# A change to a kernel

A Trainium2 kernel in raw Bass. Each change is traced through the code before it is run; then its result is given, and at the end why.

## The inputs

From the reference program:

~~~python
D_MODEL = 1024
BATCH = 1
SEQ = 256
DEPTH = 1
HEAD_DIM = 64
ATTN_HEADS = 8
ATTN_WIDTH = ATTN_HEADS * HEAD_DIM
ROPE_DIM = HEAD_DIM // 4
ROPE_THETA = 500000.0
DILATED_PATTERNS = ((128, 1), (512, 4), (2048, 16))
HG_HEADS = 4
HG_EXPAND = 128
HG_VDIM = 128
HG_KDIM = HG_HEADS * HG_EXPAND
HG_WIDTH = HG_HEADS * HG_VDIM
HG_CHUNK = 64
MIX_WIDTH = ATTN_WIDTH + HG_WIDTH
IN_SIZES = (ATTN_WIDTH, ATTN_WIDTH, ATTN_WIDTH, HG_KDIM, HG_KDIM, HG_WIDTH, HG_WIDTH)
IN_COLS = sum(IN_SIZES)
D_FF = 2816
EPS = 1e-6
NEG_INF = -1e30
DEPTH_2 = 2
CHUNK = 64
D_A = D_MODEL // 2
S5_H = 16
S5_G = D_A // S5_H
S5_P = 64
DT_MIN = 1e-3
DT_MAX = 1e-1
D_B = D_MODEL - D_A
POOL_WINDOWS = (2, 4, 8, 16)
POOL_GROUPS = len(POOL_WINDOWS)
POOL_C = D_B // POOL_GROUPS
SB_HEADS = 16
SB_HEAD_DIM = D_MODEL // SB_HEADS
SB_BLOCK = 128
N_EXPERTS = 16
N_EXPERT_GROUPS = 4
EXPERTS_PER_GROUP = N_EXPERTS // N_EXPERT_GROUPS
TOP_K = 2
D_EXPERT = 512
PLE_DIM = 256
LN_EPS = 1e-5
F32 = jnp.float32
def setup_inputs(seed=0):
    out = dict(first_inputs(seed))
    for name, value in second_inputs(seed + 1).items():
        if name != "x":
            out[name + "_2"] = value
    return out
def setup_inputs(seed=0):
    import zlib
    import numpy as np
    out = dict(_drawn_inputs(seed))
    spreads = {}
    factors = {'q_norm': 3.985,
     'k_norm': 4.227,
     's5_lambda_re_2': 64.0,
     's5_b_re_2': 3.438,
     'ffn2_norm': 3.438,
     's5_b_im_2': 6.584,
     's5_c_re_2': 2.778,
     's5_c_im_2': 3.234,
     'ln_ffn_g_2': 2.814,
     'ln_ffn_b_2': 2.954}
    for name, (base, spread) in spreads.items():
        noise = np.random.default_rng([zlib.crc32(name.encode()), seed]).standard_normal(out[name].shape)
        drawn = base * np.exp(spread * noise) if base else spread * noise
        out[name] = jnp.asarray(drawn.astype(out[name].dtype))
    for name, factor in factors.items():
        out[name] = (out[name] * factor).astype(out[name].dtype)
    return out
~~~

## The kernel

This version passes the check below. Parts that the changes do not touch are left out, as marked.

~~~python
from contextlib import ExitStack, nullcontext
import math
import numpy as np
import concourse.bass as bass
from concourse import mybir
from concourse.alu_op_type import AluOpType as ALU
F32 = mybir.dt.float32
I32 = mybir.dt.int32
F32R = mybir.dt.float32r
ACT = mybir.ActivationFunctionType
AX = mybir.AxisListType.X
T = 256
# ... lines 13 to 27 left out
    at, out = 0, {}
# ... lines 29 to 35 left out
class Signal:
# ... lines 37 to 44 left out
    def mark(self, *key, by=1):
        self.line.n += by
        self.value[key] = self.line.n
        return self.line.sem, by
    def at(self, *key):
        return self.line.sem, self.value.get(key, 1)
    def now(self):
        return self.line.sem, self.line.n
class Counting:
    def __getattr__(self, name):
        return self
    def __call__(self, *args, **kw):
        return self
    def __lt__(self, other):
        return self
    def __enter__(self):
        return self
    def __exit__(self, *args):
        return False
def build(nc, a):
    ctx = ExitStack()
    with ctx:
        base = -(-nc.sbuf_base // 512) * 512
        mem = [0]
        def place(name, at, cols, dt=F32):
            return nc.alloc_sbuf_tensor_at(name, [128, cols], dt, offset=base + 4 * at)[:, :]
        def sb(name, cols, dt=F32):
            at = mem[0]
            mem[0] += -(-cols // 16) * 16
            return place(name, at, cols, dt)
        ring = sb("ring", (RING + SPLIT) * SCOLS)
        halves = place("halves", mem[0] - (RING + SPLIT) * SCOLS, (RING + SPLIT) * SCOLS, F32R)
        xs_at = mem[0]
        Xs = sb("Xs", 2048)
        XN = sb("XN", 2048)
# ... lines 80 to 85 stand in the diff
        PR = sb("PR", pn)
        CO = sb("CO", cn)
        SM = sb("SM", 704)
        flag = sb("flag", 16, I32)[:, 0:1]
        rwh, rwl = sb("rwh", 240, F32R), sb("rwl", 240, F32R)
        identr = sb("identr", 128, F32R)
        rest = -(-mem[0] // 128) * 128
        rest_cols = (nc.sbuf_usable_end - base) // 4 - rest
        FB = 9728
        HS, HF = place("HS", rest + FB, 1024), place("HF", rest + FB + 1024, 1024)
        HTh, HTl = place("HTh", rest + FB + 2048, 1024, F32R), place("HTl", rest + FB + 3072, 1024, F32R)
        TMP = place("TMP", rest + FB + 4096, 2048)
        n_phase = [0]
        def phase(start=0):
            n_phase[0] += 1
            at, tag = [start], f"p{n_phase[0]}_"
            def carve(cols, dt=F32):
                at[0] += cols
                assert at[0] <= rest_cols, (at, rest_cols)
                return place(f"{tag}{at[0]}", rest + at[0] - cols, cols, dt)
            carve.at = at
            return carve
        banks = [ctx.enter_context(nc.psum_tensor(f"pb{i}", [128, 512], F32)) for i in range(8)]
        def sem(name):
            return ctx.enter_context(nc.semaphore(name))
        lines = []
        def line(name):
            lines.append(Line(sem(name)))
            return lines[-1]
        def signal(name, on=None):
            return Signal(on or line(name))
# ... lines 117 to 125 left out
        XT3 = [x.rearrange("p (k t) -> p k t", k=8) for x in (XTh, XTl)]
# ... lines 127 to 132 left out
        def mm(e, out, l, r, start, stop, **kw):
            return e.matmul(out, l, r, start=start, stop=stop, **kw)
        def mm3(e, out, l, r, start, stop):
            mm(e, out, l[0], r[0], start, False)
            mm(e, out, l[0], r[1], False, False)
            return mm(e, out, l[1], r[0], False, stop)
        def both(x, f):
            return [f(y) for y in x]
# ... lines 141 to 170 left out
        for i in range(2):
# ... lines 172 to 181 left out
            first = len(plan)
            for p in range(9):
                for n in range(2):
                    if p < 8:
                        for half in range(2):
                            for x in (2 * p, 2 * p + 1):
                                plan_one((("moe", i), "w13", x, n, half), a["moe_w13"][i, x, n, half])
# ... lines 189 to 191 left out
            whole.update(range(first, len(plan)))
# ... lines 193 to 212 left out
        high, low, used = signal("w_high"), signal("w_low"), signal("w_used")
        extra = [place(f"extra{i}", at, SCOLS) for i, at in enumerate((xt_at, xt_at + 2048, rest + 11520, rest + 13568, rest + 15744, rest + 17792))]
# ... lines 215 to 225 left out
        def act_split(e, c, upto):
            for n in range(c.split, min(upto + 1, len(plan))):
                if n not in whole:
                    e.wait_ge(land[home[n]], landed[n])
                    if high_gone[n] >= 0:
                        e.wait_ge(*used.at(high_gone[n]))
                    e.copy(split_of(n)[0], raw_of(n)).then_inc(*high.mark(n))
                c.split = n + 1
        def dve_split(e, c, upto):
            for n in range(c.split, min(upto + 1, len(plan))):
                if n not in whole:
                    h, l = split_of(n)
                    e.wait_ge(*high.at(n))
                    e.tensor_tensor(l, raw_of(n), h.bitcast(F32), ALU.subtract).then_inc(*low.mark(n))
                c.split = n + 1
        def weights(e, key, **view):
            n = index[key]
            e.wait_ge(*low.at(n))
# ... lines 244 to 249 left out
        def sp_stream(e):
            for n, src in enumerate(plan):
                if gone[n] >= 0:
                    e.wait_ge(*used.at(gone[n]))
# ... lines 254 to 267 left out
        def dve_rms(e, c, key, add):
            for t in range(2):
# ... lines 270 to 276 left out
                e.wait_ge(*c.chain.now())
# ... lines 278 to 281 left out
                e.wait_ge(*c.chain.now())
# ... lines 283 to 285 left out
        def act_root(e, key, between=None):
# ... lines 287 to 292 left out
        def pe_turn(e, key, src3, ready, between=None, into=(4, 5, 6, 7)):
            for t in range(2):
                if t and between:
                    between()
                for kp in range(4):
                    if kp % 2 == 0:
                        e.wait_ge(*ready(t, kp // 2))
# ... lines 300 to 304 left out
        def act_xt(e, key, weight, into=(4, 5, 6, 7)):
            for kp in range(4):
                P = banks[into[kp]]
                e.wait_ge(*turned.at(key, kp))
                if weight is None:
                    e.copy(XTh[:, kp * 512:kp * 512 + 512], P[:, :]).then_inc(*xt_high.mark(key, kp, 0))
                else:
                    for k in range(2):
                        i = 2 * kp + k
                        e.activation(XT3[0][:, i, :], P[:, k * 256:k * 256 + 256], ACT.Copy,
                                     scale=weight[:, i:i + 1]).then_inc(*xt_high.mark(key, kp, k))
        def dve_xt(e, key, weight, into=(4, 5, 6, 7)):
            for kp in range(4):
                P = banks[into[kp]]
                if weight is None:
                    f = slice(kp * 512, kp * 512 + 512)
                    e.wait_ge(*xt_high.at(key, kp, 0))
                    e.tensor_tensor(XTl[:, f], P[:, :], XTh[:, f].bitcast(F32), ALU.subtract).then_inc(*xt_low.mark(key, kp))
                else:
                    e.wait_ge(*xt_high.at(key, kp, 1))
                    for k in range(2):
                        i = 2 * kp + k
                        r = e.scalar_tensor_tensor(XT3[1][:, i, :], P[:, k * 256:k * 256 + 256], weight[:, i:i + 1],
                                                   XT3[0][:, i, :].bitcast(F32), ALU.mult, ALU.subtract)
                    r.then_inc(*xt_low.mark(key, kp))
        acc_half, acc_part = signal("acc_half"), signal("acc_part")
        def dve_add(e, key, t, h, ready, scale_x, scale_acc, first=0):
            e.wait_ge(*ready)
            x, P = X3[:, t, h * 512:h * 512 + 512], banks[first + 2 * t + h][:, :]
            if scale_x is None:
                i = e.scalar_tensor_tensor(x, P, scale_acc, x, ALU.mult, ALU.add)
            else:
                i = e.scalar_tensor_tensor(x, x, scale_x, P, ALU.mult, ALU.add)
            i.then_inc(*x_new.mark(key, t, h))
            e.wait_ge(*x_new.now())
        def acc_done(name, last, t, h):
            return used.at(last) if t and h else acc_part.at(name, t, h)
        def pe_finish(e, name, keys, lhs, n, ready=None, first=0):
            blk = [index[key] for key in keys]
            W = [both(split_of(b), lambda x: x.rearrange("p (c n) -> p c n", c=2)) for b in blk]
            for t, h in ((0, 0), (0, 1), (1, 0), (1, 1)):
                for j in range(len(keys)):
                    if t == 0 and h == 0:
                        e.wait_ge(*low.at(blk[j]))
                        if ready:
                            e.wait_ge(*ready(j))
                    for c in range(2):
                        k = n - 2 * len(keys) + 2 * j + c
                        i = mm3(e, banks[first + 2 * t + h][:, :], both(lhs(k), lambda x: x[:, t * 128:t * 128 + 128]),
                                both(W[j], lambda x: x[:, c, h * 512:h * 512 + 512]), False, k == n - 1)
                    if t and h:
                        i.then_inc(*used.mark(blk[j]))
                if not (t and h):
                    i.then_inc(*acc_part.mark(name, t, h))
        class FFN:
            def __init__(self, key, tag, groups, lag, HT):
                self.key, self.groups, self.lag, self.slots = key, groups, lag, 2 * lag + 2
# ... lines 362 to 385 stand in the diff
                for c in range(2):
                    n = 2 * g + c
                    for t in range(2):
                        for h in range(2):
                            i = mm3(e, banks[2 * t + h][:, :], both(f.hT, lambda x: x[:, n % f.slots, t * 128:t * 128 + 128]),
                                    both(W, lambda x: x[:, c, h * 512:h * 512 + 512]), n == 0, False)
                i.then_inc(*used.mark(blk))
            for g in range(f.groups):
                up(2 * g)
                up(2 * g + 1)
                if f.lag <= g < f.groups - 1:
                    down(g - f.lag)
            g = f.groups - 2
            pe_finish(e, f.key, [(f.key, "w2", g), (f.key, "w2", g + 1)], lambda n: both(f.hT, lambda x: x[:, n % f.slots, :]),
                      2 * f.groups, lambda j: f.h_low.at(f.key, 2 * (g + j) + 1))
        def act_ffn(e, c, f, aside):
            for g in range(f.groups):
                if g in aside:
# ... lines 404 to 413 stand in the diff
                    e.copy(f.hT[0][:, n % f.slots, :], HF[:, s:s + 256]).then_inc(*f.h_high.mark(f.key, n))
                    act_split(e, c, blk + SPLIT)
                if f.lag <= g < f.groups - 1:
                    act_split(e, c, index[f.key, "w2", g - f.lag] + SPLIT)
        def dve_ffn(e, c, f, aside):
            for g in range(f.groups):
                if g in aside:
                    aside[g]()
# ... lines 422 to 429 stand in the diff
                    dve_split(e, c, blk + SPLIT)
                if f.lag <= g < f.groups - 1:
                    dve_split(e, c, index[f.key, "w2", g - f.lag] + SPLIT)
        ffns = [FFN(f"ffn{i}", f"f{i}_", GROUPS, 1, (HTh, HTl)) for i in (1, 2)]
        def pe_down(e, name, lhs3, groups, first=0, kcount=8, by=1, turn=0, free=None, between=None):
            for g in groups:
                blk, W = weights(e, (name, g), c=2)
                for c, t in order(2 * g + 2 == kcount):
                    k = 2 * g + c
                    if c and t == 0 and between:
                        between()
                    for h in range(2):
                        if free and k == 0:
                            e.wait_ge(*free(2 * t + h))
                        i = mm3(e, banks[first + 2 * t + h][:, :],
                                both(lhs3, lambda x: x[:, (k + turn) % kcount, t * 128:t * 128 + 128]),
                                both(W, lambda x: x[:, c, h * 512:h * 512 + 512]), k == 0, k == kcount - 1)
                    if k == kcount - 1 and t == 0:
                        i.then_inc(*acc_half.mark(name))
                i.then_inc(*used.mark(blk, by=by))
        def pe_proj(e, key, rhs3, P, fresh=None):
            blk, W = weights(e, key, k=8)
            for c in range(2):
                for k in range(8):
                    if fresh and c == 0 and k % 2 == 0:
                        e.wait_ge(*xt_low.at(fresh, k // 2))
                    i = mm3(e, P[:, c * 256:c * 256 + 256], both(W, lambda x: x[:, k, c * 128:c * 128 + 128]),
                            both(rhs3, lambda x: x[:, k, :]), k == 0, k == 7)
            i.then_inc(*used.mark(blk))
        half_done = signal("half_done")
        def pe_tok(e, name, b0, b1, fresh=None, between=None):
            for half in range(2):
                blk, W = weights(e, (name, half), k=4)
                for t, b in ((0, b0), (1, b1)):
                    for k in range(4):
                        if fresh and t == 0 and k % 2 == 0:
                            e.wait_ge(*xt_low.at(fresh, 2 * half + k // 2))
                        i = mm3(e, banks[b][:, :], both(XT3, lambda x: x[:, 4 * half + k, t * 128:t * 128 + 128]),
                                both(W, lambda x: x[:, k, :]), half == 0 and k == 0, half == 1 and k == 3)
                    if half == 1 and t == 0:
                        i.then_inc(*half_done.mark(name))
                i.then_inc(*used.mark(blk))
                if half == 0 and between:
                    between()
        def tok_done(e, name, t):
            if t == 0:
                e.wait_ge(*half_done.at(name))
            else:
                e.wait_ge(*used.at(index[name, 1]))
# ... lines 479 to 483 left out
        def act_constants(e):
            e.wait_ge(l_par, 16)
            e.copy(rwh[:, 0:128], par("rw"))
            e.activation(rwh[:, 128:240], par("rw", 0, 112), ACT.Copy, scale=0.0).then_inc(*rw_high.mark())
            e.wait_ge(l_con, 16)
            e.copy(identr, ident).then_inc(*ident_done.mark())
# ... lines 490 to 492 left out
        def dve_constants(e, c):
# ... lines 494 to 497 left out
            e.wait_ge(*c.chain.now())
# ... lines 499 to 502 left out
            e.wait_ge(*c.chain.now())
            e.reciprocal(l1, l1).then_inc(*c.chain.mark())
            e.wait_ge(*c.chain.now())
            e.tensor_tensor(lbs, l0, l1, ALU.mult).then_inc(*c.chain.mark())
            e.wait_ge(*c.chain.now())
# ... lines 508 to 511 left out
        V, HI, SHG = carve(1024), carve(1024), carve(1024)
# ... lines 513 to 645 left out
        def pe_gate(e, first, stop):
            for n in range(first, stop):
                half, t, k, part = n // 24, n // 12 % 2, n // 3 % 4, n % 3
                blk, W = index[("w_tok", 4), half], both(split_of(index[("w_tok", 4), half]), lambda x: x.rearrange("p (k n) -> p k n", k=4))
                if n % 24 == 0:
                    e.wait_ge(*low.at(blk))
                if half == 0 and k == 0 and part == 0:
                    e.wait_ge(*qk_norm.at(1, t))
                i = mm(e, banks[6 + t][:, :], XT3[part == 2][:, 4 * half + k, t * 128:t * 128 + 128], W[part == 1][:, k, :],
                       half == 0 and k == 0 and part == 0, half == 1 and k == 3 and part == 2)
                if n % 24 == 23:
                    i.then_inc(*used.mark(blk))
                elif n == 35:
                    i.then_inc(*half_done.mark(("w_tok", 4)))
        def pe_mix(e):
            pe_proj(e, ("w_hf", 0), XT3, banks[0], "mix")
            pe_proj(e, ("w_hf", 1), XT3, banks[1])
            pe_proj(e, ("w_hq", 0), XT3, banks[2])
            pe_proj(e, ("w_hq", 1), XT3, banks[3])
# ... lines 665 to 675 left out
            for i in range(10):
# ... lines 677 to 680 left out
                elif i == 3:
# ... lines 682 to 689 left out
            pe_down(e, "w_out", XT3, range(1), 2, free=lambda b: att_max.at(6 + b) if b < 2 else pt_kept.at(4 + b))
# ... lines 691 to 694 left out
            pe_down(e, "w_out", XT3, range(1, 2), 2)
            e.wait_ge(*mix_low.at("rec", 1))
            pe_finish(e, "w_out", [("w_out", 2), ("w_out", 3)], lambda k: both(XT3, lambda x: x[:, k, :]), 8, first=2)
        def act_mix(e, c):
            act_split(e, c, index["w_hf", 0] + SPLIT - 1)
            for g in range(2):
                e.wait_ge(*used.at(index["w_hf", g]))
# ... lines 702 to 713 left out
            for i in range(2):
                for half in range(2):
                    act_split(e, c, index[("w_tok", i), half] + SPLIT - 1 + (half == 0))
# ... lines 717 to 738 left out
            def turned_p(h):
# ... lines 740 to 742 left out
                e.copy(PT[h % NP], banks[4 + h % 2][:, 0:384]).then_inc(*pt_kept.mark(h))
            def values(hp):
                e.wait_ge(*att_v.at(2 * hp + 1))
                e.copy(XT3[0][:, hp, :], banks[6 + hp % 2][:, 0:256]).then_inc(*mix_high.mark("pv", hp))
            def kept_head(h):
                e.wait_ge(*att_masked.at(h))
                e.copy(ksT[:, h * 256:h * 256 + 256], banks[h % 2][:, 256:512]).then_inc(*ks_kept.mark(h))
# ... lines 750 to 759 left out
            def rec_xt():
                for hp in range(2):
                    e.wait_ge(*rec_turned.at(hp))
                    e.activation(XTh[:, (4 + 2 * hp) * 256:(6 + 2 * hp) * 256], banks[1 - hp][:, :], ACT.Copy,
# ... lines 764 to 775 left out
            e.copy(prev[:, 0:512], banks[0][:, :]).then_inc(*state_0.mark())
            act_split(e, c, index[("w_tok", 2), 1] + SPLIT)
            for i in range(12):
# ... lines 779 to 782 left out
                elif i == 3:
                    kept(4, 6, SHG, ACT.Silu)
# ... lines 785 to 792 left out
                elif i == 10:
# ... lines 794 to 797 left out
        def dve_mix(e, c):
            for g in range(2):
                dve_split(e, c, index["w_hf", g] + SPLIT)
            e.wait_ge(*lb_done.now())
# ... lines 802 to 812 left out
            e.wait_ge(*scan_done.now())
# ... lines 814 to 818 left out
            for g in range(2):
                s = E1[:, g * 512:g * 512 + 512]
                e.wait_ge(*used.at(index["w_hq", g]))
                e.tensor_tensor(s, s, banks[2 + g][:, :], ALU.mult).then_inc(*q_dec.mark(g))
                dve_split(e, c, index["w_hq", g] + SPLIT)
            for i in range(2):
                for half in range(2):
                    dve_split(e, c, index[("w_tok", i), half] + SPLIT - 1 + (half == 0))
                for t in range(2):
                    e.wait_ge(*qk_sq.at(i, t))
                    e.tensor_reduce(hs3[i][:, t, :], q4[i][:, t, :, :], AX, ALU.add).then_inc(*c.chain.mark())
                    e.wait_ge(*c.chain.now())
# ... lines 831 to 834 left out
                    e.wait_ge(*c.chain.now())
# ... lines 836 to 847 left out
            def scaled(h):
# ... lines 849 to 851 left out
                e.wait_ge(*c.chain.now())
# ... lines 853 to 855 left out
            def values(hp):
                e.wait_ge(*mix_high.at("pv", hp))
                e.tensor_tensor(XT3[1][:, hp, :], banks[6 + hp % 2][:, 0:256], XT3[0][:, hp, :].bitcast(F32),
# ... lines 859 to 865 left out
            def states(n):
# ... lines 867 to 870 left out
                else:
                    e.wait_ge(*state_n.now())
# ... lines 873 to 879 left out
            def gated():
                e.wait_ge(*rec_root.at())
                e.reciprocal(rss, rss).then_inc(*c.chain.mark())
                e.wait_ge(*c.chain.now())
# ... lines 884 to 889 left out
            def rec_xt():
                for hp in range(2):
                    f = slice((4 + 2 * hp) * 256, (6 + 2 * hp) * 256)
                    e.wait_ge(*mix_high.at("rec", hp))
                    e.scalar_tensor_tensor(XTl[:, f], banks[1 - hp][:, :], par("hgn"), XTh[:, f].bitcast(F32), ALU.mult,
# ... lines 895 to 901 left out
            for i in range(12):
# ... lines 903 to 910 left out
                elif i == 1:
                    states(1)
                    dve_split(e, c, index[("w_tok", 4), 0] + SPLIT)
                elif i == 2:
                    states(2)
                elif i == 3:
                    dve_split(e, c, index[("w_tok", 4), 1] + SPLIT)
                elif i == 9:
                    means()
                elif i == 10:
                    gated()
# ... lines 922 to 924 left out
        def pool_mix(e, c):
# ... lines 926 to 928 left out
            for i in range(2):
                for t in range(2):
# ... lines 931 to 934 left out
                    e.wait_ge(*c.chain.now())
# ... lines 936 to 943 left out
                    e.wait_ge(*c.chain.now())
                    e.tensor_tensor(x1, R[0], R[1], ALU.subtract)
                    e.tensor_tensor(x2, R[2], R[3], ALU.add).then_inc(*roped.mark(i, t))
                    e.wait_ge(*roped.now())
        mag, r4, lam_re, lam_im = small(16), small(16), small(16), small(16)
        CS5 = place("turns", rest, 2048).rearrange("p (a c q m) -> p a c q m", a=4, c=2, q=4)
        CW = place("c_powers", rest + 2048, 4096).rearrange("p (l c j h) -> p l c j h", l=4, c=2, j=16)
        c_raw = place("c_raw", rest + 6144, 1024)
        BW = [[place(f"b_power{k}{x}", rest + 6144 + 1024 * k + 512 * x, 512) for x in range(2)] for k in range(3)]
        BW.append([par("bre"), par("bim")])
        BK = [[x.rearrange("p (q n) -> p q n", q=4) for x in y] for y in BW]
        b_lanes = place("b_lanes", rest + FB, 1024).rearrange("p (c j h) -> p c j h", c=2, j=16)
        KL = place("recent", rest + FB + 2048, 2048).rearrange("p (l q n) -> p l q n", l=4, q=4)
# ... lines 957 to 972 left out
        def dve_tables(e, c):
            lre, lim = par("lre"), par("lim")
            def then(i):
                i.then_inc(*c.chain.mark())
                e.wait_ge(*c.chain.now())
# ... lines 978 to 988 left out
            e.wait_ge(*s5_cos.now())
# ... lines 990 to 1015 left out
        def dve_lam(e, c, step):
            def then(i):
                i.then_inc(*c.chain.mark())
                e.wait_ge(*c.chain.now())
# ... lines 1020 to 1034 left out
        def pool_tables(e, c):
            A, B, C, E = (TMP[:, 512 * i:512 * i + 512] for i in range(4))
            def then(i):
                i.then_inc(*c.chain.mark())
                e.wait_ge(*c.chain.now())
# ... lines 1040 to 1096 left out
        yh, yl = place("y_high", rest + FB + 5120, 1024, F32R), place("y_low", rest + FB + 1024, 1024, F32R)
        ygs = [x.rearrange("p (k t) -> p k t", k=4) for x in (yh, yl)]
        yg = place("y", rest + 8192, 1024)
        sg = place("glu", xt_at + 2048, 1024)
# ... lines 1101 to 1105 left out
        ST = place("states", rest + 6144, 2048).rearrange("p (a c q m) -> p a c q m", a=4, c=2, q=4)
        RA, RB, RW = (place(f"rot{i}", rest + 8192 + 512 * i, 512) for i in range(3))
        b_at = pr_at + po["bre"][0]
        ZZ = [place(f"decayed{i}", b_at + 512 * i, 512) for i in range(2)]
        RP, RQ = (place(f"rot_out{i}", rest + FB + 512 * i, 512) for i in range(2))
        PM = place("windows", rest + FB + 1024, 1024).rearrange("p (g c t) -> p g c t", g=4, c=2)
# ... lines 1112 to 1173 left out
        def pe_pool_mix(e):
            blk, W = weights(e, "pool_w", k=4)
            e.wait_ge(*win_low.at(1))
            for gp in range(2):
                P = banks[gp]
                for k in range(2):
                    g = 2 * gp + k
                    i = mm3(e, P[:, k * 256:k * 256 + 256], both(W, lambda x: x[:, g, :]),
                            both(ygs, lambda x: x[:, g, :]), True, True)
                i.then_inc(*(pool_mixed.mark() if gp == 0 else used.mark(blk)))
        def pe_ssm(e):
            pe_proj(e, ("ab_u", 0), XT3, banks[0], "ssm")
            pe_proj(e, ("ab_u", 1), XT3, banks[1])
# ... lines 1187 to 1196 left out
            pe_down(e, "ab_out", XT3, range(2), turn=4)
            blk, W = weights(e, "w_glu", k=4)
            e.wait_ge(*y_low.at(3))
            for mp in range(2):
                P = banks[4 + 2 * mp]
                for c in range(2):
                    m = 2 * mp + c
                    for k in range(4):
                        i = mm3(e, P[:, c * 256:c * 256 + 256], both(W, lambda x: x[:, k, m * 128:m * 128 + 128]),
                                both(ygs, lambda x: x[:, k, :]), k == 0, k == 3)
                i.then_inc(*(glu_half.mark() if mp == 0 else used.mark(blk)))
            pe_finish(e, "ab_out", [("ab_out", 2), ("ab_out", 3)], lambda k: both(XT3, lambda x: x[:, k - 4, :]), 8,
                      lambda j: cat_low.at(j))
        def act_ssm(e, c):
            e.wait_ge(*tables_done.at())
            for n in range(2):
                e.wait_ge(*used.at(index["ab_u", n]))
                e.copy(uT[:, n * 512:n * 512 + 512], banks[n][:, :]).then_inc(*in_kept.mark(n))
# ... lines 1215 to 1217 left out
            for a_ in range(2):
                r = slice(32 * a_, 32 * a_ + 32)
                e.copy(KL[r, :, :, r], banks[2][r, :].rearrange("p (q l h) -> p l q h", q=4, l=4)).then_inc(*recent_act.mark(a_))
            act_split(e, c, index["ab_v", 0] + SPLIT)
            for t in range(2):
                tok_done(e, "ab_v", t)
                e.copy(VT3[:, t, :], banks[t][:, :]).then_inc(*v_kept.mark(t))
            act_split(e, c, index["ab_v", 1] + SPLIT)
            for gp in range(2):
                e.wait_ge(*windowed.at(gp))
                e.copy(yh[:, gp * 512:gp * 512 + 512], banks[2 + gp][:, :]).then_inc(*win_high.mark(gp))
            for g in range(4):
                if g % 2 == 0:
                    e.wait_ge(*(used.at(index["pool_w"]) if g else pool_mixed.at()))
# ... lines 1232 to 1234 left out
            for q in range(4):
                e.wait_ge(*y_done.at(q))
                e.activation(yg3[:, q, :], y_bank(q), ACT.Gelu_apprx_tanh).then_inc(*y_gelu.mark(q))
                e.wait_ge(*y_gelu.now())
                e.copy(ygs[0][:, q, :], yg3[:, q, :]).then_inc(*y_high.mark(q))
# ... lines 1240 to 1242 left out
            for mp in range(2):
                dst = sg[:, mp * 512:mp * 512 + 512]
                e.wait_ge(*(used.at(index["w_glu"]) if mp else glu_half.at()))
                e.activation(dst, banks[4 + 2 * mp][:, :], ACT.Sigmoid).then_inc(*glu_sig.mark(mp))
                e.wait_ge(*glu_done.at(mp))
                e.copy(XTh[:, mp * 512:mp * 512 + 512], dst).then_inc(*cat_high.mark(mp))
            act_split(e, c, index["w_glu"] + SPLIT)
        def dve_ssm(e, c):
            def then(i):
                i.then_inc(*c.chain.mark())
                e.wait_ge(*c.chain.now())
            def unit(a_):
# ... lines 1255 to 1262 left out
                e.wait_ge(*rotated.now())
# ... lines 1264 to 1267 left out
                e.wait_ge(*decayed.now())
# ... lines 1269 to 1281 left out
            e.wait_ge(*recent_dve.now())
# ... lines 1283 to 1294 left out
            e.wait_ge(*state_re.now())
            e.wait_ge(*state_im.at(3))
            e.tensor_copy(RW[:, 0:1], RW[:, 0:1]).then_inc(*rotated.mark("all"))
            for g in range(4):
                P = banks[g // 2]
                e.wait_ge(*pool_high.at(g | 1))
                e.scalar_tensor_tensor(XT3[1][:, 4 + g, :], P[:, g % 2 * 256:g % 2 * 256 + 256], par("ps", g, 1),
                                       XT3[0][:, 4 + g, :].bitcast(F32), ALU.mult, ALU.subtract).then_inc(*pool_low.mark(g))
# ... lines 1303 to 1307 left out
            for mp in range(2):
# ... lines 1309 to 1312 left out
                e.tensor_tensor(XTl[:, f], sg[:, f], XTh[:, f].bitcast(F32), ALU.subtract).then_inc(*cat_low.mark(mp))
            dve_split(e, c, index["w_glu"] + SPLIT)
        def pool_ssm(e, c):
            e.wait_ge(*used.at(ffns[1].last))
            e.memset(KL, 0.0).then_inc(*recent_zero.mark())
            for a_ in range(4):
# ... lines 1319 to 1323 left out
                e.wait_ge(*c.chain.now())
# ... lines 1325 to 1331 left out
        moe_half, moe_end = ([sem(f"moe_{x}{i}") for i in range(2)] for x in ("half", "end"))
# ... lines 1333 to 1342 left out
        def dve_norm(e, c, i, add):
            def then(s):
                s.then_inc(*c.chain.mark())
                e.wait_ge(*c.chain.now())
# ... lines 1347 to 1380 left out
            e.wait_ge(*x_new.now())
# ... lines 1382 to 1460 left out
        def act_stick(e, c):
# ... lines 1462 to 1465 left out
            def values(g):
                for hp in (2 * g, 2 * g + 1):
                    e.wait_ge(*sb_o.at(hp))
                    e.copy(OT3[0][:, hp, :], values_bank(hp)[:, 0:256]).then_inc(*o_high.mark(hp))
            for v in range(2):
                for half in range(2):
                    act_split(e, c, index[("sb_v", v), half] + SPLIT - 1 + (half == 0))
                for t in range(2):
                    tok_done(e, ("sb_v", v), t)
                    e.copy(SV3[:, t, v * 512:v * 512 + 512], banks[4 + 2 * v + t][:, :]).then_inc(*sv_kept.mark(v, t))
            act_split(e, c, index[("sb_v", 1), 1] + SPLIT)
            for g in range(4):
                e.wait_ge(*used.at(index["sb_q", g]))
# ... lines 1479 to 1501 left out
        def dve_stick(e, c):
# ... lines 1503 to 1513 left out
            for g in range(4):
                e.wait_ge(*used.at(index["sb_k", g]))
# ... lines 1516 to 1564 left out
        scores, gated, ple_kept = signal("scores"), signal("gated"), signal("ple_kept")
# ... lines 1566 to 1571 left out
        def pe_ple_proj(e, i):
            key = "stick" if i else "ssm"
            n, W = weights(e, ("p", i), k=2)
            blk, V = weights(e, (("ple_proj", i), 0), k=2)
# ... lines 1576 to 1584 left out
            j.then_inc(*used.mark(blk, by=2))
# ... lines 1586 to 1590 left out
        def act_ple_last(e, i):
            e.wait_ge(*used.at(index[("ple_proj", i), 0]))
            e.copy(ple[:, 1536:2048], banks[3][:, :]).then_inc(*ple_kept.mark(i))
# ... lines 1594 to 1607 left out
        def act_logits(e, i):
            e.wait_ge(*logits.at(i))
            e.copy(LGT[0:16, :], banks[0][0:16, 0:256]).then_inc(*logits_kept.mark(i))
# ... lines 1611 to 1613 left out
        def dve_router(e, c, i):
            def then(j):
                j.then_inc(*c.chain.mark())
                e.wait_ge(*c.chain.now())
# ... lines 1618 to 1646 left out
            e.tensor_tensor(g3, g3, wsum.unsqueeze(2).to_broadcast([128, 2, 16]), ALU.mult).then_inc(*gated.mark(i))
        def pe_places(e, i):
            P = banks[0]
            mask2 = mask.rearrange("p (t e) -> p t e", t=2)
            e.wait_ge(*gated.at(i))
# ... lines 1652 to 1657 left out
        def dve_places(e, c, i):
            def then(j):
                j.then_inc(*c.chain.mark())
                e.wait_ge(*c.chain.now())
# ... lines 1662 to 1700 left out
        def act_before_moe(e, c, i):
# ... lines 1702 to 1705 left out
            e.copy(XNr, Xs).then_inc(*x_copied.mark(i))
            for b in (0, 1, 3, 2):
                if b == 0:
                    e.wait_ge(*acc_half.at(("ple_gate", i)))
                elif b == 3:
                    e.wait_ge(*used.at(index[("ple_gate", i), 3]))
                e.activation(gate_sig[:, b * 512:b * 512 + 512], banks[4 + b][:, :], ACT.Sigmoid).then_inc(*ple_gate.mark(i, b))
            for q, b in enumerate((0, 1, 3, 2)):
                e.wait_ge(*first_gathered.at(i, q))
                e.copy(XG[0][:, q * 512:q * 512 + 512], banks[4 + b][:, :]).then_inc(*first_kept.mark(i, q))
        def dve_before_moe(e, c, i):
# ... lines 1717 to 1720 left out
            e.wait_ge(*gated.at(i))
            e.tensor_copy(gate_parts[:, :, 0:16], g3).then_inc(*c.chain.mark())
            e.wait_ge(*c.chain.now())
# ... lines 1724 to 1730 left out
            for b in (0, 1, 3, 2):
                dst = ple[:, b * 512:b * 512 + 512]
                x = X3[:, b // 2, (b % 2) * 512:(b % 2) * 512 + 512]
                e.wait_ge(*ple_gate.at(i, b))
                e.tensor_tensor(dst, dst, gate_sig[:, b * 512:b * 512 + 512], ALU.mult).then_inc(*ple_mul.mark(i, b))
                e.wait_ge(*ple_mul.now())
                e.scalar_tensor_tensor(x, x, ALPHA, dst, ALU.mult, ALU.add).then_inc(*ple_added.mark(i, b))
# ... lines 1738 to 1742 left out
            e.wait_ge(*c.chain.now())
# ... lines 1744 to 1768 left out
        def pe_slots(e, s):
            i = s.i
            def up(p, n, half):
                U = banks[5 + n]
                if half == 0 and p:
                    e.wait_ge(*s.mul.at(p - 1, n))
                    if n == 0 and p % 2 == 0:
                        e.wait_ge(*s.x_kept.at(p // 2, 3))
                elif p == 0 and n == 0:
                    e.wait_ge(*first_kept.at(i, 2 * half + 1))
                blk = [whole_weights(e, (s.key, "w13", x, n, half)) for x in experts(p)]
                for k in range(4):
                    for x in range(2):
# ... lines 1782 to 1785 left out
                        if k == 3:
                            j.then_inc(*used.mark(blk[x][0]))
            def turn(p, n):
                e.wait_ge(*s.mul.at(p, n))
# ... lines 1790 to 1796 left out
            def down(p, h):
# ... lines 1798 to 1801 left out
                else:
                    e.wait_ge(*s.h_kept.at(p, 1))
                    if p == 7:
                        e.wait_ge(*s.mul.at(7, 1))
# ... lines 1806 to 1809 left out
                blk = [whole_weights(e, (s.key, "w2", x, h)) for x in experts(p)]
                for c in range(4):
# ... lines 1812 to 1814 left out
                    for x in range(2):
                        r = slice(64 * x, 64 * x + 64)
                        j = mm(e, D[r, :], HT4[p % 2][:, c, r], blk[x][1][:, c, :], c == 0, c == 3)
                        if c == 3:
                            j.then_inc(*used.mark(blk[x][0]))
# ... lines 1820 to 1876 left out
        def act_slots(e, c, s):
            i = s.i
            def silu(p, n):
                e.wait_ge(*used.at(index[s.key, "w13", 2 * p + 1, n, 1]))
                if p:
                    e.wait_ge(*s.mul.at(p - 1, n))
                e.activation(SL[n], banks[5 + n][:, 0:256], ACT.Silu).then_inc(*s.silu.mark(p, n))
            def kept(p, n):
                e.wait_ge(*s.turned.at(p, n))
                e.copy(HT4[p % 2][:, 2 * n:2 * n + 2, :], banks[7][:, 0:256]).then_inc(*s.h_kept.mark(p, n))
            def high(p, h):
                e.wait_ge(*used.at(index[s.key, "w2", 2 * p + 1, h]))
# ... lines 1889 to 1893 left out
            for q in (1, 3):
                e.wait_ge(*s.spread_t.at(q))
                e.copy(SG3[:, 2 * q:2 * q + 2, :], banks[q][:, :]).then_inc(*s.spread_a.mark(q))
# ... lines 1897 to 1909 left out
        def dve_slots(e, c, s):
            i = s.i
            def mul(p, n):
                e.wait_ge(*s.silu.at(p, n))
                if p:
                    e.wait_ge(*s.turned.at(p - 1, n))
                e.tensor_tensor(HM[n], SL[n], banks[5 + n][:, 256:512], ALU.mult).then_inc(*s.mul.mark(p, n))
# ... lines 1917 to 1919 left out
            def low(p, h):
# ... lines 1921 to 1948 left out
        def pe_dense(e, f):
            i = f.i
            g3 = gat.rearrange("p (t e) -> p t e", t=2)
            def up(p, n):
# ... lines 1953 to 1956 left out
                for x in range(2):
                    blk = [whole_weights(e, (f.key, "w13", 2 * p + x, n, half)) for half in range(2)]
# ... lines 1959 to 1962 left out
                j.then_inc(*used.mark(blk[1][0], by=4))
            def down(p, h):
                e.wait_ge(*f.h.at(p, 1))
                for x in range(2):
                    blk, W = whole_weights(e, (f.key, "w2", 2 * p + x, h))
# ... lines 1968 to 1973 left out
                    j.then_inc(*used.mark(blk))
# ... lines 1975 to 2007 left out
            e.wait_ge(*used.now())
            e.sem_inc(moe_half[i], 1)
            e.sem_inc(moe_end[i], 1)
        def act_dense(e, c, f):
# ... lines 2012 to 2014 left out
            for ep in range(8):
                e.wait_ge(*f.rows.at(ep))
                e.copy(GG[:, 512 * ep:512 * ep + 512], banks[4 + (ep + 1) % 4][:, :]).then_inc(*f.gates.mark(ep))
            for p in range(8):
                for n in range(2):
                    e.wait_ge(*used.at(index[f.key, "w13", 2 * p + 1, n, 1]))
# ... lines 2021 to 2026 left out
                    j.then_inc(*f.silu.mark(p, n))
        def dve_dense(e, c, f):
# ... lines 2029 to 2034 left out
            for p in range(8):
                for n in range(2):
                    e.wait_ge(*f.silu.at(p, n))
                    for x in range(2):
                        j = e.tensor_tensor(SD[x], SD[x], banks[5 + 2 * x][:, :], ALU.mult)
                    j.then_inc(*f.mul.mark(p, n))
                    e.wait_ge(*f.mul.now())
                    e.wait_ge(*f.gates.at(p))
                    if n == 0 and p >= 2:
                        e.wait_ge(*used.at(index[f.key, "w2", 2 * p - 3, 1]))
# ... lines 2045 to 2244 left out
    for n, key in (("bre", "s5_b_re_2"), ("bim", "s5_b_im_2")):
# ... lines 2246 to 2252 left out
    for key in ("s5_c_re_2", "s5_c_im_2"):
# ... lines 2254 to 2260 left out
    for key in ("s5_b_re_2", "s5_b_im_2"):
# ... lines 2262 to 2313 left out
~~~

## The check

Each version is built for the chip and then run in the instruction-level simulator with its race detector on. The run must end, and the outputs must be finite and agree with the reference within bounds. A version can fail by a data race, a semaphore race, a deadlock, NaN or inf, wrong values, a read of memory that it has not written, or a refusal by the build. The simulator fills memory that was never written with NaN and refuses most reads of bytes that still belong to an earlier tile. The race detector takes semaphore waits and drains, with what follows from them, as order. Queue order serves between TensorE's matmuls and transposes, except in the row-tile case below; on another engine it does not order a compute instruction's write after an earlier compute instruction's read, whatever the distance. It also counts as data races, when nothing orders them, two engines on one PSUM bank and 32-partition quadrant, reads included; two matmuls from different row tiles of one tiling mode into one bank and quadrant; and two Pool instructions in which different Q7 cores both read or both write the same 16 partitions, the cores being counted from each operand's start partition. A wait on an engine's compute instruction covers its earlier compute instructions. Most reads of SBUF or PSUM bytes last written under another tensor's name are refused, padding included.

## Change 1, to the kernel above

~~~diff
--- before.py
+++ after.py
@@ -80,6 +80,7 @@
         XNr = place("XNr", mem[0] - 2048, 2048, F32R)
         xt_at = mem[0]
         XTh, XTl = sb("XTh", 2048, F32R), sb("XTl", 2048, F32R)
+        XHL = place("XHL", xt_at, 4096, F32R).rearrange("p (z k t) -> p z k t", z=2, k=8)
         po, pn = offsets(PARAMS)
         co, cn = offsets(CONSTS)
         pr_at = mem[0]
@@ -362,24 +363,28 @@
                 self.hT = both(HT, lambda x: x.rearrange("p (s t) -> p s t", s=self.slots))
                 self.silu, self.mul = signal(tag + "silu"), signal(tag + "mul")
                 self.h_high, self.h_low = signal(tag + "h_high"), signal(tag + "h_low")
+                self.gated, self.summed = signal(tag + "gated"), signal(tag + "summed")
                 self.last = index[key, "w2", groups - 1]
             def freed(self, n):
                 return index[self.key, "w2", (n - self.slots) // 2]
         def order(last):
             return ((0, 0), (1, 0), (0, 1), (1, 1)) if last else ((0, 0), (0, 1), (1, 0), (1, 1))
+        def up_bank(n, half):
+            return banks[4 + n % 2 * 2 + half][:, :]
         def pe_ffn(e, f):
             def up(n):
                 blk, W = weights(e, (f.key, "w13", n), k=8)
                 W = both(W, lambda x: x.rearrange("p k (c f) -> p k c f", c=2))
-                if n >= 4:
-                    e.wait_ge(*f.mul.at(f.key, n - 4))
                 for half in range(2):
+                    if n >= 2:
+                        e.wait_ge(*f.summed.at(f.key, n - 2, half))
+                    P = up_bank(n, half)
                     for k in range(8):
                         if n == 0 and half == 0 and k % 2 == 0:
                             e.wait_ge(*xt_low.at(f.key, k // 2))
-                        i = mm3(e, banks[4 + n % 4][:, half * 256:half * 256 + 256], both(W, lambda x: x[:, k, half, :]),
-                                both(XT3, lambda x: x[:, k, :]), k == 0, k == 7)
-                i.then_inc(*used.mark(blk))
+                        mm(e, P.rearrange("p (z t) -> p z t", z=2), W[0][:, k, half, :], XHL[:, :, k, :], k == 0, False)
+                        i = mm(e, P[:, 0:256], W[1][:, k, half, :], XT3[0][:, k, :], False, k == 7)
+                    i.then_inc(*(used.mark(blk) if half else f.gated.mark(f.key, n)))
             def down(g):
                 blk, W = weights(e, (f.key, "w2", g), c=2)
                 e.wait_ge(*f.h_low.at(f.key, 2 * g + 1))
@@ -404,10 +409,8 @@
                     aside[g]()
                 for n in (2 * g, 2 * g + 1):
                     blk, s = index[f.key, "w13", n], n % 4 * 256
-                    e.wait_ge(*used.at(blk))
-                    if n >= 4:
-                        e.wait_ge(*f.mul.at(f.key, n - 4))
-                    e.activation(HS[:, s:s + 256], banks[4 + n % 4][:, 0:256], ACT.Silu).then_inc(*f.silu.mark(f.key, n))
+                    e.wait_ge(*f.summed.at(f.key, n, 0))
+                    e.activation(HS[:, s:s + 256], HS[:, s:s + 256], ACT.Silu).then_inc(*f.silu.mark(f.key, n))
                     e.wait_ge(*f.mul.at(f.key, n))
                     if n >= f.slots:
                         e.wait_ge(*used.at(f.freed(n)))
@@ -422,8 +425,15 @@
                 for n in (2 * g, 2 * g + 1):
                     blk, s = index[f.key, "w13", n], n % 4 * 256
                     hs, hf = HS[:, s:s + 256], HF[:, s:s + 256]
+                    for half, dst in ((0, hs), (1, hf)):
+                        P = up_bank(n, half)
+                        e.wait_ge(*(used.at(blk) if half else f.gated.at(f.key, n)))
+                        e.tensor_copy(dst, P[:, 256:512]).then_inc(*c.chain.mark())
+                        e.wait_ge(*c.chain.now())
+                        e.tensor_tensor(dst, P[:, 0:256], dst, ALU.add).then_inc(*f.summed.mark(f.key, n, half))
                     e.wait_ge(*f.silu.at(f.key, n))
-                    e.tensor_tensor(hf, hs, banks[4 + n % 4][:, 256:512], ALU.mult).then_inc(*f.mul.mark(f.key, n))
+                    e.wait_ge(*f.summed.now())
+                    e.tensor_tensor(hf, hs, hf, ALU.mult).then_inc(*f.mul.mark(f.key, n))
                     e.wait_ge(*f.h_high.at(f.key, n))
                     e.tensor_tensor(f.hT[1][:, n % f.slots, :], hf, f.hT[0][:, n % f.slots, :].bitcast(F32),
                                     ALU.subtract).then_inc(*f.h_low.mark(f.key, n))
~~~

### Trace

1. The hunks.
- Hunk 1 adds `XHL`, a float32r tensor of 4096 columns at `xt_at`, viewed `p z k t` with z=2, k=8, t=256.
- Hunk 2 adds the signals `gated` and `summed` and `up_bank(n, half)` = bank `4 + n % 2 * 2 + half`. It replaces `mm3` in `up` by two matmuls, one reading `XHL`. TensorE's wait on `f.mul` at n-4 becomes a wait on `f.summed` at n-2.
- Hunk 3: ScalarE's Silu runs in place on `HS` and waits on `summed(n, 0)`. The waits on `used.at(blk)` and `f.mul(n-4)` go.
- Hunk 4: VectorE sums the two halves of each bank into `hs` and `hf`, then multiplies in place into `hf`.

2. Bytes of `XHL`. `sb` places at `mem[0]` and advances by the columns rounded up to 16. `XTh` covers columns `xt_at` to `xt_at+2047` and `XTl` covers `xt_at+2048` to `xt_at+4095`. `XHL` covers both, 16384 bytes a partition. z=0 is `XTh`, z=1 is `XTl`, and the z step is 2048 elements, inside the 4096-element row. `place` does not move `mem[0]`, so no space is added. The geometry is right.

3. Who writes those bytes, and under which name? `place` calls `nc.alloc_sbuf_tensor_at(name, ...)`, so "XHL" is a tensor of its own. `up(0)` waits on `xt_low.at(f.key, k // 2)`. The writers behind that signal are:
- `act_xt`: `e.copy(XTh[...])` or `e.activation(XT3[0][:, i, :], ...)`.
- `dve_xt`: `e.tensor_tensor(XTl[:, f], ...)` or `scalar_tensor_tensor(XT3[1][:, i, :], ...)`.

`XT3` is built from `(XTh, XTl)`, and the diff leaves that line alone. The name `XHL` appears twice in the diff, at its placement and as the moving operand `XHL[:, :, k, :]`. No instruction writes through it.

4. The first read. Take ffn1, n=0, half=0, k=0. TensorE waits on `low.at(n)` in `weights`, then on `xt_low(key, 0)`. The `dve_xt` instruction that marks it waited on `xt_high(key, 0, ·)`, so both halves for k=0 and k=1 are written. The matmul then reads `XHL` columns 0-255 and 2048-2303. These bytes were last written as "XTh" and "XTl". The check states that most reads of bytes last written under another tensor's name are refused. The wait gives order, but it does not change the name. This is the first changed instruction that TensorE runs, and every schedule reaches it.

5. Does the passing code treat aliases differently? `XNr` lies over `XN` and is written under its own name by `e.copy(XNr, Xs)`. Where another dtype is needed on the same tensor, the code uses `.bitcast(F32)`, as in `XTh[:, f].bitcast(F32)`. `XHL` has no such writer, so step 4 stands.

6. Legality at build, which would come earlier. The wide matmul has stationary `W[0][:, k, half, :]` of 128×128, moving [128, 2, 256] and output [128, 2, 256]. That is 512 fp32, 2 KiB. The Trainium skill, "PSUM — Partial Sum Buffer", allows one bank of 512 columns per matmul and at most one PSUM tensor input per VectorE instruction. `tensor_tensor(dst, P[:, 0:256], dst, ALU.add)` has one PSUM input. The final multiply has two SBUF inputs, both starting at partition 0. The z step of 2048 fits the 16-bit step field. `W` and `XHL` are both float32r. Four new semaphores arise, two for each of two FFNs. The total cannot be formed, since most `signal` calls are left out.

7. Accumulation. For k=0 the wide matmul has start set, clears the bank's bits and writes columns 0-511. The narrow matmul has no start and adds onto columns 0-255, whose bits are set. After k=7, columns 0-255 hold Wh·Xh + Wl·Xh and columns 256-511 hold Wh·Xl. Their sum is the three terms of `mm3`. Each group has a whole bank to itself, so no start clears another open group. The values would agree.

8. PSUM reuse. n=0 uses banks 4 and 5, n=1 uses 6 and 7, n=2 uses 4 and 5 again. For n=2, half=0, TensorE waits on `summed(0, 0)`, the add that last reads bank 4. The copy before it is covered by the same wait. VectorE reads only after `gated(n)` or `used(blk)`, both attached to the last narrow matmul of the half. ScalarE no longer reads these banks in the loop, which leaves only the TensorE and VectorE pair, ordered both ways.

9. Banks at entry. `act_xt` and `dve_xt` read `banks[into[kp]]`, by default 4 to 7. The first start write into bank 4 follows `xt_low(0)`, which covers both readers of bank 4. Bank 5 is first written at half=1, after the waits on `xt_low(0..3)` at k=0, 2, 4, 6. Banks 6 and 7 come later on the same queue, so all four are free. The `into` passed for the FFN keys is in lines left out.

10. `HS` and `HF` reuse, slot `n % 4`. At n=4 VectorE's copy overwrites slot 0 of `HS`. Its latest earlier accessors were Silu(0), covered by `f.silu.at(0)`, and mul(0), a VectorE read. Queue order does not count for that read. VectorE waited on `h_high(0)`, and ScalarE issued that copy after waiting on `f.mul.at(0)`, so mul(0) is covered. For `HF` slot 0, ScalarE's copy is covered by `h_high(0)`. The subtract of n=0 is an earlier VectorE instruction, covered by the `c.chain.now()` wait at n=1. Both slots are safe.

11. Within one n. The copy is followed by the `chain` wait and then the add. Silu waits on `summed(n, 0)`. The multiply waits on `silu(n)` and on `summed.now()`, which is 2n+2, the mark of half 1. The removed ScalarE wait on `mul(n-4)` is implied, since ScalarE waits on `f.mul.at` for every n in its own loop. At n=0 the first write to `HS` and `HF` is now VectorE's. Those bytes are shared with other phases whose guards are left out.

12. Deadlock. With lag 1, TensorE runs up(0), up(1), up(2), up(3), down(0). up(2) needs `summed(0, ·)`, which VectorE marks after up(0). up(3) needs `summed(1, ·)`, which follows `h_high(0)` and a `dve_split`. Neither needs down(0). ScalarE's `freed(n)` wait starts at n=4 with w2 block 0, and down(0) needs `low` of its own block and `h_low(1)`. The last groups end in `pe_finish`, which waits on `h_low` as before. The printed lines close no cycle. The ring's `high_gone` and the `aside` bodies are left out.

13. Weighing. The arithmetic, bank reuse and semaphores hold on the printed lines, and no operand breaks a stated hardware rule. One fault is certain on every schedule: the first wide matmul of ffn1 reads through "XHL" bytes last written as "XTh" and "XTl". A build refusal over the three-dimensional matmul operands or the semaphore count would come earlier, but nothing printed points to one. The run is expected to stop at that first read.

Verdict before the run: it reads memory that it has not written, or goes out of bounds (chance of passing: 5 in 100).

### Result

The version read memory that it had not written, or went out of bounds.

~~~text
RuntimeError: Attempt to read data for sbuf tensor XHL_56 (id: 13) accessed memory that's potentially conflicting with
  - XTh_54 (line 70, 
~~~

## Trying a fix

Step 4 found this: the refused tensor XHL_56 is the moving operand `XHL[:, :, k, :]`, and conflicting XTh_54 is the name its bytes were written under; the message is cut at "(line 70,". The repair needs one tensor, with `XTh` and `XTl` as slices of it.

~~~diff
--- before.py
+++ after.py
@@ -80,6 +80,7 @@
         XNr = place("XNr", mem[0] - 2048, 2048, F32R)
         xt_at = mem[0]
-        XTh, XTl = sb("XTh", 2048, F32R), sb("XTl", 2048, F32R)
-        XHL = place("XHL", xt_at, 4096, F32R).rearrange("p (z k t) -> p z k t", z=2, k=8)
+        XTHL = sb("XTHL", 4096, F32R)
+        XTh, XTl = XTHL[:, 0:2048], XTHL[:, 2048:4096]
+        XHL = XTHL.rearrange("p (z k t) -> p z k t", z=2, k=8)
         po, pn = offsets(PARAMS)
         co, cn = offsets(CONSTS)
~~~

Every write through `XTh`, `XTl` or `XT3` and the wide read now carry one name. The start stays `xt_at` and the total stays 4096 columns, so no address moves. The change's arithmetic and waits held in steps 7 to 12. What remains is risk in left-out code that may need two separate tensors or overlay part of these bytes, and a race around the first `HS` write that the early stop hid. A pass is likely. Chance of passing: 84 in 100.

The patched version passed the check.

The pass confirms that one name for writer and reader is enough, and that no race or deadlock lay behind the early stop. The patch moves no address and adds no wait, so the program does the same as before and only the name check falls quiet; the patched version was not run on a chip. It gives up nothing of the change.

## Why change 1 failed

The deciding rule comes from the check's description: most reads of bytes last written under another tensor's name are refused. Before the change, TensorE read these bytes through `XT3`, under the writers' own names.

In raw Bass the order comes from the semaphores, and `xt_low` orders this read after both writes. By the code, a chip would read the intended bytes (not run), and only the checker objects.

The trace in hindsight. The forecast before the first run was right, and steps 3 and 4 decided it. The failing run settles step 6's doubts: the build accepted the [128, 2, 256] operands and the four added semaphores. Steps 9, 11 and 12 rested in part on left-out lines (`into`, the guards of `HS` and `HF`, `high_gone`, `aside`). The failing run stopped before testing them; the patched version ran to the end with no race, no deadlock and values within bounds. The trace named no second fault, and none showed.

To carry over. When a change places a new named tensor over bytes that existing tensors occupy, find who last writes those bytes before its first read and under which name. A semaphore wait orders the read but does not satisfy the name check, whereas views of one allocation do.
